# A change to a kernel

A Trainium2 kernel in raw Bass. Each change is traced through the code before it is run; then its result is given, and at the end why.

## The inputs

From the reference program:

~~~python
D_MODEL = 1024
BATCH = 1
SEQ = 512
DEPTH = 1
MEM_LEN = 256
A_HEADS = 8
A_HEAD_DIM = 64
A_WIDTH = A_HEADS * A_HEAD_DIM
MOBA_BLOCK = 256
MOBA_TOPK = 3
Q_BLOCK = 128
G_HEADS = 4
G_WIDTH = D_MODEL - A_WIDTH
G_HEAD_V = G_WIDTH // G_HEADS
G_KEY_WIDTH = G_WIDTH // 2
G_HEAD_K = G_KEY_WIDTH // G_HEADS
G_GATE_RANK = 16
G_GATE_NORM = 16.0
G_CHUNK = 64
MIX_WIDTH = A_WIDTH + G_WIDTH
IN_SPLITS = (A_WIDTH, A_WIDTH, A_WIDTH, G_KEY_WIDTH, G_KEY_WIDTH, G_WIDTH, G_GATE_RANK, G_WIDTH)
IN_COLS = 3 * A_WIDTH + 2 * G_KEY_WIDTH + G_WIDTH + G_GATE_RANK + G_WIDTH
X_HEADS = 4
X_HEAD_DIM = D_MODEL // X_HEADS
D_FF = 4 * D_MODEL
RP_BUCKETS = 32
RP_MAX_DIST = 128
EPS = 1e-6
GMLP_WIDTH = 512
GMLP_GROUPS = 4
GMLP_GROUP_DIM = GMLP_WIDTH // GMLP_GROUPS
CHUNK = 128
ATTN_PATTERNS = ((128, 1), (512, 4), (2048, 16))
N_ATTN_GROUPS = len(ATTN_PATTERNS)
HEADS_PER_GROUP = 4
HEAD_DIM = 128
ATTN_GROUP_WIDTH = HEADS_PER_GROUP * HEAD_DIM
ROPE_DIM = HEAD_DIM // 4
def setup_inputs(seed=0):
    out = dict(first_inputs(seed))
    for name, value in second_inputs(seed + 1).items():
        if name != "x":
            out[name + "_2"] = value
    return out
def setup_inputs(seed=0):
    import zlib
    import numpy as np
    out = dict(_drawn_inputs(seed))
    spreads = {}
    factors = {'norm_xattn': 8.0,
     'norm_mem': 6.001,
     'b_gate_2': 8.0,
     'ln_v_bias_2': 5.854,
     'norm_mlp': 3.855}
    for name, (base, spread) in spreads.items():
        noise = np.random.default_rng([zlib.crc32(name.encode()), seed]).standard_normal(out[name].shape)
        drawn = base * np.exp(spread * noise) if base else spread * noise
        out[name] = __import__('jax').numpy.asarray(drawn.astype(out[name].dtype))
    for name, factor in factors.items():
        out[name] = (out[name] * factor).astype(out[name].dtype)
    return out
~~~

## The kernel

This version passes the check below. Parts that the changes do not touch are left out, as marked.

~~~python
import math
from contextlib import ExitStack
from itertools import chain
import numpy as np
import concourse.bass as bass
from concourse import mybir
F32 = mybir.dt.float32
F32R = mybir.dt.float32r
I32 = mybir.dt.int32
ACT = mybir.ActivationFunctionType
ALU = mybir.AluOpType
AX = mybir.AxisListType
P = 128
T = 512
TT = T // P
D = 1024
KC = D // P
M = 256
# ... lines 19 to 23 left out
FF = 4096
# ... lines 25 to 27 left out
RADIUS = 64
# ... lines 29 to 33 left out
LEVELS = (64, 32, 16, 8, 4, 2, 1)
WORDS = 1024
# ... lines 36 to 44 left out
NCOLS = _at
# ... lines 46 to 50 left out
def stream_groups():
# ... lines 52 to 64 left out
    out += [("w_branch_a_2", 0, 512, 0, D), ("w_branch_b_2", 0, 512, 0, D)]
    out += [("w_out_2", 0, D, 512 * n, 512) for n in range(2)]
    out += mlp("w_up_2", "w_down_2")
    return out
GROUPS = stream_groups()
# ... lines 70 to 78 stand in the diff
class Step:
    def __init__(self, kind, banks, fill, *, n=0, h=0, p=None, out=None, major=None, src=None, dst=None, rows=KC,
                 half=0, first=False, splits=(), ready=None, bank=0, blk=0, mid=None,
                 after=None, tiles=TT, gains=(), chunks=(), row=None, row_n=0, qk_ready=None,
                 of=None, fused=(), units=(), tiles_free=(), held=None, roped=None, packed=None, rstd=None, xn=None, hi=None, xrows=None, smax=None, merged=None, nmax=None, part=None, sum_a=None, sq=None, nth=0, halved=False, mode=None, made=None, splits_lo=None, yg=None, banks_of=(0, TT), mean=None, sq_sum=None, last=False):
        self.kind, self.banks, self.fill = kind, banks, fill
        self.n, self.h, self.p = n, h, p
        self.out, self.major, self.src, self.dst = out, major, src, dst
        self.rows, self.half, self.bank, self.blk, self.mid = rows, half, bank, blk, mid
        self.first, self.splits = first, splits
        self.ready, self.qk_ready, self.after = ready, qk_ready, after
        self.tiles, self.gains, self.chunks, self.row, self.row_n = tiles, gains, chunks, row, row_n
        self.of = of
        self.fused = fused
        self.units, self.tiles_free, self.held = units, tiles_free, held
        self.roped, self.packed, self.rstd, self.xn, self.hi, self.xrows, self.smax, self.merged = (
            roped, packed, rstd, xn, hi, xrows, smax, merged)
        self.part, self.sum_a, self.sq = part, sum_a, sq
        self.nth, self.halved, self.mode, self.made = nth, halved, mode, made
        self.yg, self.banks_of = yg, banks_of
        self.last = last
# ... lines 100 to 102 left out
class Schedule:
# ... lines 104 to 108 left out
        self.n_units, self.slot, self.n_raw, self.n_down = 0, 0, 0, 0
# ... lines 110 to 122 left out
    def count(self, name, n):
        c = [self.counts.get(name, 0), 0]
        self.counts[name] = c[0] + n
        if self.body is not None:
            self.open.append((c, ("count", name)))
        return c
    def add(self, kind, banks=(), counts=(), **more):
        fields = dict(more)
        for name, n in dict(counts).items():
            fields[name] = self.count(name, n)
        st = Step(kind, list(banks), [self.fill(b) for b in banks], **fields)
        (self.items if self.body is None else self.body).append(st)
        return st
# ... lines 136 to 143 left out
        self.slot = (self.slot + 1) % 8
# ... lines 145 to 149 left out
        out, first = [], self.n_units
# ... lines 151 to 178 left out
        elif kind in UNITS:
# ... lines 180 to 183 left out
        self.before = (list(self.fills), dict(self.counts), self.group, self.n_units, self.n_raw, self.n_down)
# ... lines 185 to 205 left out
        for u, slot in zip(self.coming, self.again):
# ... lines 207 to 209 left out
        self.slot = (self.again[-1] + 1) % 8
# ... lines 211 to 216 left out
    def bank_steps(self, out, major, src, rows=KC, banks=4, halves=1, ready=None, blk=0, mid=None, dst=None, p=None,
# ... lines 218 to 225 left out
        steps = halves * banks
        free = [] if g == 0 else [(b, self.fills_of(b)) for b in ((3, 5) if pairs else (self.last_bank,))]
        for i in range(steps):
# ... lines 229 to 259 left out
            st = self.add("gemm", [bank], counts, out=out, major=major, src=src, rows=rows, half=half,
                          first=(b == 0), splits=splits, splits_lo=splits_lo, units=[self.placed(u) for u in self.mine],
                          ready=ready if i == (1 if pairs else steps - 1 if fused else 0) else None, bank=bank, nth=b, halved=halves_ready, blk=blk, mid=mid, dst=dst, p=p,
                          after=after, part=self.count("lo_a", 0))
# ... lines 264 to 288 left out
    def products(self, dst, first=False, last=False):
        g = self.group
        self.group += 1
        self.mine = self.coming
        self.coming = self.units_of(g + 1)
        if self.body is not None and self.group == self.before[2] + 4:
            for u, slot in zip(self.coming, self.again):
                u.slot = slot
        place = {u.slot: j for j, u in enumerate(self.mine)}
        ends = []
        squared = self.count("sq", 0)
        if last:
            sums, held = None, self.count("lo_a", 4)
            self.add("whole", held=held, sq=squared, dst="act")
        else:
# ... lines 304 to 310 stand in the diff
                after = place.get(u.slot, -1)
                if after + 1 == j:
                    splits.append(self.split_of(u, [ends[after]] if after >= 0 else [(3, self.fills_of(3))]))
            ends.append((bank + 1, self.cell(self.fills[bank + 1] + 1, ("bank", bank + 1))))
            yield self.add("product", banks, n=j, dst=dst, first=first, last=last, splits=splits,
                           units=[self.placed(self.mine[j])], held=held, of=ends, sum_a=sums, sq=squared)
        self.last_bank = bank + 1
def at(count, turn, plus=0):
    value, growth = count
    if turn is None or growth == 0:
        return value + plus
    assert value + plus > 0
    return turn * growth + (value + plus)
# ... lines 324 to 332 left out
def make_schedule():
# ... lines 334 to 336 left out
    def go(steps, n):
        for _ in range(n):
            next(steps, None)
# ... lines 340 to 344 left out
        st = s.add("scale", counts={"rstd": 1, "xn": 1}, src=src, n=tt)
# ... lines 346 to 350 left out
    def transposed(tiles, gains, dst, src, of=None):
        chunks = [4, 5, 6, 7, 0, 1, 2, 3] if src == "mix" else list(range(KC))
        st = s.add("turn", range(KC), {"hi": KC}, tiles=tiles, gains=gains, dst=dst, src=src, chunks=chunks,
                   ready=all_out() if src == "mix" else None, of=of)
        return [(chunks.index(c), st.fill[chunks.index(c)], 1) for c in range(KC)]
    def norm(gain, dst, tiles=TT, of=None):
# ... lines 357 to 360 left out
        sq = s.add("square", counts={"sq_sum": 1}, mode=mode, n=tt, half=half, row_n=row_n, made=made, ready=[(st.bank, st.fill[0], 1)])
# ... lines 362 to 366 left out
    def moments(mode, tt, yg=None):
        st = s.add("moments", (), {"rstd": 1}, mode=mode, n=tt, yg=yg, mean=s.added["mix" if mode == "mix" else (mode, tt)])
        s.rstd_at[mode, tt] = st.rstd[0]
    def apply(mode, tt, halves=(0, 1)):
        counts = {"final": {"xn": 1}, "mix": {"xrows": 2}, "last": {}}[mode]
        from_psum = mode == "mix"
        st = s.add("apply", (), counts, mode=mode, n=tt, chunks=halves, rstd=[s.rstd_at[mode, tt], 0],
                   made=None if from_psum else [s.gained[mode, tt], 0], ready=s.gained[mode, tt] if from_psum else None)
# ... lines 375 to 379 left out
        st = s.add("again", (), {"rstd": 1, "sq_sum": 2}, n=tt, xrows=s.applied[tt], mean=s.added["again", tt])
        s.rstd_at["again", tt] = st.rstd[0]
    def gain(tt):
        st = s.add("gain", (), {"xn": 2}, n=tt, rstd=[s.rstd_at["again", tt], 0])
# ... lines 384 to 386 left out
        st = s.add("turn2", (b, b + 1), mode=mode, n=tt, xn=s.scaled_at[tt])
        s.turned[tt] = st
        return filled_by(st)
    def turned(tt, sides=(0, 1), lowered_too=True):
# ... lines 391 to 394 left out
    def lowered(tt, sides=(0, 1)):
# ... lines 396 to 398 left out
        for tt in range(TT):
# ... lines 400 to 403 left out
    def all_out():
        return [(b, s.fills_of(b), 0) for b in range(8)]
    def filled_by(st):
        return [(b, f, 1) for b, f in zip(st.banks, st.fill)]
    def run_mlp(dst, after_last, last):
        def up(after=None):
            s.gemm("up", "T", "act", pairs=True, dst=dst, after=after)
        def down(first=False):
            for _ in s.products(dst, first):
                pass
        sums = s.count("sum_a", 4)
        s.add("parts", held=s.count("lo_a", 7), sum_a=sums, sq=s.count("sq", 0), dst=dst)
        up()
        down(first=True)
        up()
        down()
        s.begin_loop((CHUNKS - 4) // 2)
        for _ in range(2):
# ... lines 422 to 444 stand in the diff
    act_ready = norm("norm_mix", "act", of="opening")
# ... lines 446 to 450 left out
    steps = s.bank_steps("vg", "tok", "act")
# ... lines 452 to 454 left out
    last = len(LEVELS)
    s.levels = {last: s.add("level", SIDE, n=last, qk_ready=qk_ready)}
    go(steps, 4)
    steps = chain(s.bank_steps("rg", "tok", "act"), s.bank_steps("qa", "T", "act"), s.bank_steps("ka", "T", "act"),
                  s.bank_steps("va", "tok", "act", banks_at=(0, 1, 2, 0)))
# ... lines 460 to 471 left out
    for tt in range(MT):
# ... lines 473 to 486 left out
        st = s.add("mem_turn", banks, {"hi": len(chunks)}, chunks=chunks, xn=s.scaled)
# ... lines 488 to 498 left out
    steps = chain(s.bank_steps("kx", "T", "memT", ready=mem_ready, blk=0, banks_at=(0, 1, 0, 1)),
                  s.bank_steps("kx", "T", "memT", blk=1, banks_at=(0, 1, 0, 1)),
                  s.bank_steps("vx", "tok", "memT", banks=2, blk=0), s.bank_steps("vx", "tok", "memT", banks=2, blk=1))
# ... lines 502 to 530 left out
    st = s.add("og_turn", (4, 5, 6, 7), {"hi": 4})
# ... lines 532 to 538 left out
    steps = s.bank_steps("qx", "T", "act", ready=act_ready, blk=0)
# ... lines 540 to 543 left out
    steps = s.bank_steps("qx", "T", "act", blk=1)
# ... lines 545 to 554 left out
    xo = s.ahead(s.bank_steps("add", "tok", "mid", dst="x", blk=0, in_parts=True))
# ... lines 556 to 570 left out
    tile_by_tile(s.bank_steps("add", "tok", "mid", dst="x", blk=1), lambda tt: scale("x", tt, "evac"))
# ... lines 572 to 576 left out
        for dst in ("q", "k"):
            yield from s.bank_steps("rope", "T", "act", halved=halved if dst == "q" else None, of=of, dst=dst, p=p, after=roped[0])
            roped[0] = s.add("rope", counts={"roped": 1, "packed": 0}, dst=dst, p=p).roped
    def first_end(steps):
        turned_at = [None] * TT
        for tt in range(TT):
# ... lines 583 to 598 left out
        of = []
# ... lines 600 to 602 left out
        turned_at[3] = turn2("final", 3)
        turned(3)
        s.add("half", of=of, ready=[], banks_of=(3, 4))
        s.add("row2", counts={"rstd": 1, "xrows": TT}, made=[s.gained["final", 0], 0])
# ... lines 607 to 613 stand in the diff
        v_ready, mine = ready(), roped[0]
        qk_banks = lambda h: (4, 5) if p == 0 else (4 + h % 2,)
        t_banks = (4, 5) if p == 0 else (6,)
        steps = project(p + 1) if p + 1 < PATTERNS else s.bank_steps("v", "tok", "act")
# ... lines 618 to 641 left out
    steps = s.bank_steps("gate", "T", "act", blk=0)
    go(steps, 4)
    s.add("ybsum", ready=attended)
    steps = s.bank_steps("gate", "T", "act", blk=1)
# ... lines 646 to 658 left out
    first = list(s.bank_steps("mix", "tok", "act", ready=merged_ready, blk=0))
    guard("mix", ("sq_mix", first[-1].yg), (4, 8), EPS)
    steps, turned_at = s.bank_steps("mix", "tok", "act", blk=1), []
    for tt in range(TT):
        st = next(steps)
# ... lines 664 to 679 left out
    of = []
    s.add("half", of=of, ready=turned_at[0] + turned_at[1], banks_of=(0, 2))
# ... lines 682 to 688 stand in the diff
            square("last", tt, 0, next(steps), 5)
            if tt >= 1:
                apply("last", tt - 1, (0,) if tt == TT - 1 else (0, 1))
            if tt == TT - 1:
                guard(("last", tt), ("sq_sum", s.first_half), (4 + tt, 5 + tt), EPS)
            square("last", tt, 1, next(steps), 5)
            if tt == TT - 1:
                apply("last", tt - 1, (1,))
# ... lines 697 to 703 stand in the diff
    with ExitStack() as ctx:
        def sem(name):
            return ctx.enter_context(nc.semaphore(name))
        slab_bytes = 212800 + 8 * 1024
        base = -(-nc.sbuf_base // 64) * 64
        ctx.enter_context(nc.sbuf_tensor("slab", [P, slab_bytes], mybir.dt.uint8, align_bytes=64))
        top = [0]
        KB = 1024
        region = {}
# ... lines 713 to 717 left out
        def place(name, where, shape, dtype=F32, skip=0):
            return nc.alloc_sbuf_tensor_at(name, [P] + shape, dtype, offset=base + region[where] + skip)
# ... lines 720 to 722 left out
        w_hi = place("w_hi", "whi", [8, WORDS], F32R)
        w_lo = place("w_lo", "wlo", [8, WORDS], F32R)
        act_hi = place("act_hi", "act", [KC, T], F32R)
        act_lo = place("act_lo", "act", [KC, T], F32R, 16 * KB)
# ... lines 727 to 730 left out
        def const(name, shape, dtype=F32, rows=P):
            n = int(np.prod(shape)) * 4
            t = nc.alloc_sbuf_tensor_at(name, [rows] + shape, dtype, offset=base + region["const"] + cat[0])
# ... lines 734 to 737 left out
        cols = const("cols", [NCOLS])
# ... lines 739 to 743 left out
        phase = cat[0]
# ... lines 745 to 808 left out
        sq = place("sq", "v", [4, T])
        s1, s2, s3, s4 = (place(name, "u", [2, 2 * P], skip=2 * n * KB) for n, name in enumerate(("s1", "s2", "s3", "s4")))
        a_hi = place("a_hi", "mid", [7, 2, 2 * P], F32R)
        a_lo = place("a_lo", "mid", [7, 2, 2 * P], F32R, 14 * KB)
        t2 = place("t2", "mid", [WORDS], skip=28 * KB)
# ... lines 814 to 825 stand in the diff
        qk_b = {"q": [slot(f"q_b{p}", (6, 1, 6)[p], [B_HEADS, T]) for p in range(PATTERNS)],
# ... lines 827 to 841 left out
        h_tok = place("h_tok", "mid", [TT, D])
        waste = place("waste", "mid", [2, D], skip=16 * KB)
        gained = {"final": y, "mix": h_tok, "last": h_tok}
        psum = ctx.enter_context(nc.psum_tensor("banks", [P, 8, 512], F32))
# ... lines 846 to 852 stand in the diff
        raw_in = [sem(f"raw_in{n}") for n in range(RAW)]
# ... lines 854 to 856 left out
        hi_made = sem("hi_made")
# ... lines 858 to 866 stand in the diff
        xn_made = sem("xn_made")
# ... lines 868 to 892 left out
        stored = sem("stored")
# ... lines 894 to 916 left out
        def wait_ready(eng, ready, turn):
            for b, count, plus in ready:
                wait(eng, bank_free[b], at(count, turn, plus))
# ... lines 920 to 938 left out
        def block_sums(eng, st, turn):
            eng.wait_ge(sq_made, at(st.sq, turn))
            wait(eng, lo_a, at(st.held, turn))
            eng.tensor_tensor(s1[:], sq[:, 0:2, low_], sq[:, 2:4, low_], ALU.add).then_inc(sum_a, 1)
            eng.wait_ge(sum_a, at(st.sum_a, turn, 1))
            eng.tensor_tensor(s3[:], sq[:, 0:2, top_], sq[:, 0:2, low_], ALU.subtract).then_inc(sum_a, 1)
            eng.tensor_tensor(s2[:], s1[:], sq[:, 0:2, top_], ALU.subtract).then_inc(sum_a, 1)
            eng.wait_ge(sum_a, at(st.sum_a, turn, 3))
            eng.tensor_tensor(s4[:], sq[:, 2:4, top_], s2[:], ALU.subtract).then_inc(sum_a, 1)
# ... lines 948 to 956 stand in the diff
            if st.out == "kx":
# ... lines 958 to 977 left out
        def _(sp):
# ... lines 979 to 985 left out
            def load(kind, slot, tile, free, turn):
                wait(sp, lo_w, at(free, turn))
                t = at(tile, turn)
                src = a["weights"][t] if isinstance(t, int) else a["weights"][bass.ds(t, 1)].rearrange("o p w -> p (o w)")
# ... lines 990 to 1015 left out
            for tt in range(TT):
# ... lines 1017 to 1030 stand in the diff
                    pe.matmul(psum[:, 7, :], g_both[:, 0, :], g_both[:, 4:8, :].rearrange("q c r -> q (c r)"), start=True, stop=True)
            def begin(bank, count, turn):
                wait(pe, bank_free[bank], at(count, turn))
# ... lines 1034 to 1059 left out
            def contract(st, k, tile, tokens=None):
                slot = st.units[tile][1]
                b, n = st.bank, st.nth
# ... lines 1063 to 1071 stand in the diff
                    act = (act_hi[:, k, :], act_lo[:, k, :])
                w = [x_[:, slot, (k % 2) * 512:(k % 2) * 512 + 512] for x_ in (w_hi, w_lo)]
                start, stop = k == 0, k == st.rows - 1
                if st.major == "T":
                    lhs, wide = [x_[:, n * P:n * P + P] for x_ in w], M if st.src == "memT" else T
# ... lines 1077 to 1084 stand in the diff
                    act = [x_[:, n * P:n * P + P] for x_ in act]
                return product(psum[:, b, :], act, w, start, stop)
# ... lines 1087 to 1110 left out
            def handle(st, turn):
# ... lines 1112 to 1116 left out
                elif k == "half":
                    first, end = st.banks_of
                    half_of(st.of[first:end], 0, st.ready, turn)
                elif k == "turn2":
                    src = h_tok if st.mode == "final" else y
# ... lines 1122 to 1128 left out
                elif k == "product":
                    unit, slot = st.units[0]
                    pe.wait_ge(lo_w, at(unit, turn, 1))
                    pe.wait_ge(lo_a, at(st.held, turn, st.n - 6))
                    for t, b in enumerate(st.banks):
# ... lines 1134 to 1140 stand in the diff
                    for n, tt in [(n, tt) for tt in range(st.tiles) for n in in_turn(tt)]:
                        if st.of == "opening" and n == 0:
# ... lines 1143 to 1148 left out
                        if n == 0 and st.of in (None, "opening"):
                            pe.wait_ge(xn_made, at(st.src, turn, tt + 1))
# ... lines 1151 to 1382 left out
        def _(act):
            step = [0]
            def then(ins):
                step[0] += 1
                ins.then_inc(act_step, 1)
                act.wait_ge(act_step, step[0])
# ... lines 1389 to 1463 left out
            def handle(st, turn):
# ... lines 1465 to 1474 left out
                elif k == "product":
# ... lines 1476 to 1478 left out
                    act.wait_ge(sq_made, at(st.sq, turn))
                    for j in (st.n - 1, st.n) if st.n == 6 else (st.n - 1,):
                        if j >= 0:
                            b, count = st.of[j]
                            act.wait_ge(bank_done[b], at(count, turn))
                            part_hi(st, j, turn)
# ... lines 1485 to 1495 stand in the diff
                    act.wait_ge(sq_made, at(st.sq, turn))
                    for j in range(7):
                        part_hi(st, j, turn)
                elif k == "scale_rms":
                    src, junk = (mem, memn) if st.src == "mem" else (x, y)
# ... lines 1501 to 1513 left out
                elif k == "square":
                    tt, part = st.n, slice(512 * st.half, 512 * st.half + 512)
                    halves = [sumsq[:, 4 + tt:5 + tt], sumsq[:, 8 + tt:9 + tt]]
# ... lines 1517 to 1526 left out
                elif k == "moments":
# ... lines 1528 to 1532 left out
                    first = one(sumsq, 4)
                    if st.mode == "final":
                        first = one(sumsq, 12)
# ... lines 1536 to 1686 left out
        def _(dve):
            step = [0]
            def then(ins):
                step[0] += 1
                ins.then_inc(dve_step, 1)
                dve.wait_ge(dve_step, step[0])
            def split(st, turn):
                for n, slot, kind, raw, load, free in st.splits_lo:
# ... lines 1695 to 1733 stand in the diff
                if plain is not None and not plain[3]:
                    filled()
                    dve.tensor_scalar(plain[0], plain[1], plain[2], None, ALU.mult).then_inc(bank_free[b], 1)
                elif st.out == "vx":
                    part = slice(512 * st.blk, 512 * st.blk + 512)
                    dve.wait_ge(hi_made, at(st.hi, turn, 1))
                    dve.tensor_tensor(vx_lo[:, b, part], psum[:, b, :], vx_hi[:, b, part], ALU.subtract).then_inc(bank_free[b], 1)
                elif st.out == "rg":
                    dve.wait_ge(sig_made, b + 1)
                    dve.tensor_tensor(sg[:, b, :], psum[:, b, :], sg[:, b, :], ALU.mult).then_inc(bank_free[b], 1)
                elif st.out == "add":
                    filled()
                    dst = {"x": x, "y": y}[st.dst]
# ... lines 1747 to 1758 stand in the diff
                    dve.tensor_tensor(sq[:, b, :], sq[:, b, :], sq[:, b, :], ALU.mult).then_inc(sq_made, 1)
                    if st.nth == TT - 1:
# ... lines 1761 to 1764 left out
                elif st.out == "mix":
                    dve.wait_ge(row_in, 16 * 4)
                    dve.wait_ge(sq_mix, at(st.yg, turn, 1))
                    cols_of = slice(512 * st.blk, 512 * st.blk + 512)
                    dve.tensor_tensor(h_tok[:, st.nth, cols_of], psum[:, b, :], row[:, cols_of], ALU.mult).then_inc(bank_free[b], 1)
# ... lines 1770 to 1773 left out
                elif st.out == "merge":
# ... lines 1775 to 1779 left out
                    if (st.half, b) == (1, TT - 1):
                        dve.wait_ge(hi_made, at(st.hi, turn, 1))
                        dve.tensor_tensor(act_lo[:, 4 + b, :], ga, act_hi[:, 4 + b, :], ALU.subtract).then_inc(bank_free[b], 1)
            def handle(st, turn):
                k = st.kind
                if k == "start":
                    split(st, turn)
                    if st.n == 1:
                        dve.wait_ge(glr_hi, 2)
                        for n in range(2):
                            hi, lo = (slice(k * G_RANK, k * G_RANK + G_RANK) for k in (2 * n, 2 * n + 1))
                            dve.tensor_tensor(g_both[:, :, lo], g_raw[:], g_both[:, :, hi], ALU.subtract).then_inc(glr_lo, 1)
                elif k == "gemm":
# ... lines 1793 to 1811 stand in the diff
                    split(st, turn)
                elif k == "parts":
# ... lines 1814 to 1821 stand in the diff
                    dve.wait_ge(rstd_made, at(st.rstd, turn, 1))
                    dve.tensor_scalar(dst[:, tt, :], src[:, tt, :], rstd[:, tt:tt + 1], None, ALU.mult).then_inc(xn_made, 1)
                elif k == "square" and st.half == 0 and (st.mode, st.n) == ("last", TT - 1):
# ... lines 1825 to 1827 left out
                    dve.tensor_tensor(h_tok[:, st.n, 0:512], y[:, st.n, 0:512], row[:, 0:512], ALU.mult).then_inc(xg_first, 1)
                elif k == "square" and st.half == 1:
                    wait_ready(dve, st.ready, turn)
                    dve.wait_ge(row_in, 16 * st.row_n)
                    src = x if st.mode == "final" else y
                    dve.tensor_tensor(gained[st.mode][:, st.n, 512:D], src[:, st.n, 512:D], row[:, 512:D], ALU.mult).then_inc(xg_last, 1)
                    dve.wait_ge(xg_last, at(st.made, turn, 1))
                elif k == "apply":
                    tt, xg = st.n, gained[st.mode]
# ... lines 1837 to 1842 left out
                    if st.mode == "final":
                        dve.wait_ge(row2_in, 16)
                        dve.scalar_tensor_tensor(h_tok[:, tt, :], xg[:, tt, :], r, row2[:], ALU.mult, ALU.mult).then_inc(xn_made, 1)
                    elif st.mode == "mix":
                        dve.wait_ge(x_rows, TT)
                        for half in range(2):
                            part = slice(512 * half, 512 * half + 512)
                            dve.scalar_tensor_tensor(x[:, tt, part], xg[:, tt, part], r, x[:, tt, part], ALU.mult, ALU.add
# ... lines 1851 to 1860 stand in the diff
                    dve.wait_ge({"sq_sum": sq_sum, "sq_mix": sq_mix}[signal], at(count, turn, 1))
# ... lines 1862 to 2132 left out
        def _(pool):
# ... lines 2134 to 2144 left out
            def handle(st, turn):
                k = st.kind
                if k == "tsum":
                    if st.ready is not None:
                        wait_ready(pool, st.ready, turn)
                    first = [4 * c for c in st.held]
# ... lines 2151 to 2155 left out
                    pool.wait_ge(sum_w, at(first, turn, 1))
                    pool.tensor_tensor(t2[:], w_down[:, 3, :], t1[:], ALU.subtract).then_inc(sum_w, 1)
                    pool.tensor_tensor(w_down[:, 1, :], w_down[:, 3, :], w_down[:, 1, :], ALU.subtract).then_inc(sum_w, 1)
                    pool.wait_ge(down_in[2], at(landed_at, turn, 16))
                    pool.wait_ge(sum_w, at(first, turn, 2))
                    pool.tensor_tensor(t4[:], w_down[:, 2, :], t2[:], ALU.subtract).then_inc(sum_w, 1)
                elif k == "sums":
                    block_sums(pool, st, turn)
                elif k == "product" and not st.last:
                    for j in (st.n - 1, st.n) if st.n == 6 else (st.n - 1,):
# ... lines 2166 to 2180 stand in the diff
                        pool.wait_ge(hi_made, at(st.hi, turn, 1))
                        pool.tensor_tensor(act_lo[:, 4 * st.half + b, :], gate[st.half][:, b, :], act_hi[:, 4 * st.half + b, :],
                                           ALU.subtract).then_inc(bank_free[b], 1)
# ... lines 2184 to 2211 left out
                elif k == "load2":
# ... lines 2213 to 2215 left out
                    pool.dma_start(sine[:], a["sine"]).then_inc(b2_in, 16)
                    pool.dma_start(band[:], a["band"]).then_inc(b2_in, 16)
# ... lines 2218 to 2234 stand in the diff
                    if st.n == TT - 1 and st.mode != "last":
                        if st.mode == "mix":
# ... lines 2237 to 2260 left out
                elif k == "stats":
                    wait_ready(pool, st.ready, turn)
                    src, dst = mden[:, st.p].rearrange("q t h s -> q t (h s)"), stat_dram[st.p]
                    if st.p == 0:
                        pool.dma_start(dst.rearrange("(t q) v -> q t v", t=TT), src).then_inc(stat_out, 16)
                    else:
                        pool.dma_start(dst.rearrange("(m r) v -> m r v", r=4), src).then_inc(stat_out, 16)
                elif k == "joint":
# ... lines 2269 to 2271 left out
                    pool.dma_start(share_dram.rearrange("p (q v) -> q p v", q=P), share[:].rearrange("q p t h -> q p (t h)")).then_inc(share_out, 16)
                    pool.wait_ge(share_out, 16)
# ... lines 2274 to 2291 stand in the diff
                c_, e_, l_ = view(cum[:]), view(ex_g[:]), view(lev[n % 2][:])
# ... lines 2293 to 2297 left out
                pool.tensor_tensor(e_[:, :, 0, :], ref, c_[:, :, 0, :], ALU.subtract).then_inc(lev_diff, 1)
                pool.tensor_tensor(e_[:, :, 1, :], c_[:, :, 1, :], ref, ALU.subtract).then_inc(lev_diff, 1)
                if n >= 2:
                    for b, count in zip(s.levels[n - 2].banks, s.levels[n - 2].fill):
                        pool.wait_ge(bank_done[b], at(count, None, 1))
# ... lines 2303 to 2319 left out
    half = ROPE_DIM // 2
# ... lines 2321 to 2338 left out
    for name, r0, rows, c0, n in GROUPS:
# ... lines 2340 to 2348 left out
    up = inputs["w_gate_up"][0]
# ... lines 2350 to 2367 left out
~~~

## The check

Each version is built for the chip and then run in the instruction-level simulator with its race detector on. The run must end, and the outputs must be finite and agree with the reference within bounds. A version can fail by a data race, a semaphore race, a deadlock, NaN or inf, wrong values, a read of memory that it has not written, or a refusal by the build. The simulator fills memory that was never written with NaN and refuses most reads of bytes that still belong to an earlier tile.

## Change 1, to the kernel above

~~~diff
--- before.py
+++ after.py
@@ -70,9 +70,11 @@
 RAW = 2
 def seven(g):
     name, row0 = GROUPS[g][:2]
-    return row0 < {"w_down": FF - 2 * T, "w_down_2": FF - T}.get(name, 0)
+    return row0 < {"w_down": FF - T, "w_down_2": FF - T}.get(name, 0)
 UNITS = ("b11", "b21", "t2", "t1", "t3", "b22", "t4")
-INTO = ("q1", (0, 0), "q6", "q5", "q7", (0, 1), (1, 0))
+INTO = ((0, 0), (0, 0), (0, 1), (1, 1), (1, 1), (0, 1), (1, 0))
+OPENS = (0, 2, 3, 6)
+GOES_ON = (2, 4, 5, 6)
 class Unit:
     def __init__(self, n, slot, source, load):
         self.n, self.slot, self.source, self.load = n, slot, source, load
@@ -304,7 +306,7 @@
             sums = self.add("sums", counts={"sum_a": 4}, sq=squared, held=self.count("lo_a", 0)).sum_a
             held = self.count("lo_a", 7)
         for j in range(7):
-            bank = (4, 6, 0, 2, 4, 6, 2)[j] if last else 4 + 2 * (j % 2)
+            bank = 4 + 2 * (j % 2)
             banks = (bank, bank + 1)
             splits = []
             for u in self.coming:
@@ -422,23 +424,11 @@
             up()
             down()
         s.end_loop()
-        if dst == "x":
-            s.add("whole", held=s.count("lo_a", 1), sq=s.count("sq", 0), dst="parts")
-            up(after="fold")
-            after_last()
-            steps = s.bank_steps("add", "tok", "parts", rows=4, halves=2, dst=dst)
-            go(steps, 1)
-            s.add("whole", held=s.count("lo_a", 4), sq=s.count("sq", 0), dst="act")
-            go(steps, 16)
-            last(s.bank_steps("add", "tok", "act", rows=4, halves=2, dst=dst, by_tile=True))
-        else:
-            up()
-            for st in s.products(dst, last=True):
-                taken = filled_by(st)
-                if st.n == 0:
-                    s.add("unpark", ready=taken, dst=dst)
-                s.add("fold", n=st.n, ready=taken, dst=dst)
-            last(s.bank_steps("add", "tok", "act", rows=4, halves=2, dst=dst, by_tile=True))
+        up()
+        for st in s.products(dst, last=True):
+            pass
+        after_last(filled_by(st))
+        last(s.bank_steps("add", "tok", "act", rows=4, halves=2, dst=dst, by_tile=True))
     for tt in range(TT):
         scale("x", tt, "x")
     s.add("start", n=0, splits=[s.split_of(u, []) for u in s.coming[0:1]])
@@ -607,7 +597,7 @@
         s.project0 = project(0, turned_at[2] + turned_at[3], of)
         go(s.project0, 4)
     s.gemm("up", "T", "act", ready=act_ready, pairs=True)
-    run_mlp("x", lambda: s.add("load2", ready=all_out()), first_end)
+    run_mlp("x", lambda taken: s.add("load2", ready=taken), first_end)
     go(s.project0, 16)
     for p in range(PATTERNS):
         s.gemm("v2", "tok", "act", p=p)
@@ -682,7 +672,6 @@
     turned_at.append(turn2("mix", 3))
     turned(3)
     s.add("half", of=of, ready=[], banks_of=(2, 4))
-    s.add("park", ready=all_out()[4:])
     s.gemm("up", "T", "act", pairs=True, halved=turned_at[2] + turned_at[3], of=of)
     def second_end(steps):
         for tt in range(TT):
@@ -697,7 +686,7 @@
             moments("last", tt)
         next(steps, None)
         apply("last", 3)
-    run_mlp("y", lambda: None, second_end)
+    run_mlp("y", lambda taken: None, second_end)
     return s
 def two_blocks(nc, a, out):
     s = make_schedule()
@@ -814,12 +803,9 @@
         t1 = place("t1", "more", [WORDS])
         t4 = place("t4", "more", [WORDS], skip=4 * KB)
         w_down = nc.alloc_sbuf_tensor_at("w_down", [P, 4, WORDS], F32, offset=base + region["const"] + phase)
-        x_late = nc.alloc_sbuf_tensor_at("x_late", [P, TT, D], F32, offset=base + region["const"] + phase)
         top_, low_ = slice(0, 2 * P), slice(2 * P, T)
         parts = (sq[:, 0:2, top_], sq[:, 2:4, top_], s2[:], s1[:], s3[:], s4[:], sq[:, 2:4, low_])
         part_sums = (0, 0, 3, 1, 2, 4, 0)
-        sums = {dst: place(f"sums_{dst}", where, [4, 2, 512]) for dst, where in (("x", "y"), ("y", "x"))}
-        sums_of = {dst: {f"q{n}": sums[dst][:, k] for k, n in enumerate((1, 6, 5, 7))} for dst in "xy"}
         slot = lambda name, n, shape, skip=0: place(name, *(("y", shape, F32, 8 * KB * n + skip) if n < 2 else
                                                            ("uv"[n - 2], shape, F32, skip) if n < 4 else
                                                            ("mid", shape, F32, 8 * KB * (n - 4) + skip)))
@@ -846,7 +832,6 @@
         bias_dram = nc.dram_tensor("bias_dram", [A_HEADS, REL], F32).ap()
         skew_dram = nc.dram_tensor("skew_dram", [A_HEADS, P, REL], F32).ap()
         stat_dram = nc.dram_tensor("stat_dram", [PATTERNS, T, B_HEADS * 2], F32).ap()
-        x_dram = nc.dram_tensor("x_dram", [P, TT * D], F32).ap()
         share_dram = nc.dram_tensor("share_dram", [PATTERNS, T * B_HEADS], F32).ap()
         bank_done = [sem(f"bank_done{b}") for b in range(8)]
         bank_free = [sem(f"bank_free{b}") for b in range(8)]
@@ -858,9 +843,6 @@
         down_in = [sem(f"down_in{n}") for n in range(4)]
         sum_w = sem("sum_w")
         tile_done = sem("tile_done")
-        fold_made, parked, x_again = sem("fold_made"), sem("parked"), sem("x_again")
-        fold_in = {name: sem(f"fold_{name}") for name in ("x11", "x22_q5", "x22")}
-        q7_made = sem("q7_made")
         sq_made = sem("sq_made")
         hi_a, lo_a, sum_a = sem("hi_a"), sem("lo_a"), sem("sum_a")
         rstd_made = sem("rstd_made")
@@ -948,9 +930,6 @@
         def part_lo(eng, st, j, turn):
             eng.wait_ge(hi_a, at(st.held, turn, j + 1))
             eng.tensor_tensor(a_lo[:, j], parts[j], a_hi[:, j], ALU.subtract).then_inc(lo_a, 1)
-        def quarters(dst):
-            rows_of = {"x": x, "y": y}[dst]
-            return [rows_of[:, 2 * rows:2 * rows + 2, 512 * cols_:512 * cols_ + 512] for rows in range(2) for cols_ in range(2)]
         def copies_of(st):
             b, half = st.nth, st.half
             full = psum[:, st.bank, :]
@@ -1017,14 +996,14 @@
                 for half in range(2):
                     cols_of = slice(512 * half, 512 * half + 512)
                     sp.wait_ge(out_made, 2 * tt + half + 1)
-                    sp.dma_start(out[P * tt:P * tt + P, cols_of], x_late[:, tt, cols_of]).then_inc(stored, 16)
+                    sp.dma_start(out[P * tt:P * tt + P, cols_of], x[:, tt, cols_of]).then_inc(stored, 16)
             sp.wait_ge(stored, 16 * 2 * TT)
         @block.tensor
         def _(pe):
-            def product(out_ap, lhs, rhs, start, stop):
-                pe.matmul(out_ap, lhs[0], rhs[0], start=start, stop=False)
-                pe.matmul(out_ap, lhs[0], rhs[1], start=False, stop=False)
-                return pe.matmul(out_ap, lhs[1], rhs[0], start=False, stop=stop)
+            def product(out_ap, lhs, rhs, start, stop, goes_on=False):
+                pe.matmul(out_ap, lhs[0], rhs[0], start=start, stop=False, skip_group_check=goes_on)
+                pe.matmul(out_ap, lhs[0], rhs[1], start=False, stop=False, skip_group_check=goes_on)
+                return pe.matmul(out_ap, lhs[1], rhs[0], start=False, stop=stop, skip_group_check=goes_on)
             def warm(n):
                 pe.wait_ge(pad_made, 2)
                 for _ in range(n):
@@ -1063,9 +1042,6 @@
                 if st.src == "mid":
                     m = k // 4 if st.mid is None else st.mid
                     act = (mid_hi[m][:, k % 4, :], mid_lo[m][:, k % 4, :])
-                elif st.src == "parts":
-                    m = ((0, 1), (2, 6))[n // 2][k // 2]
-                    act = [x_[:, m, k % 2, n % 2 * P:n % 2 * P + P] for x_ in (a_hi, a_lo)]
                 elif st.src == "memT":
                     act = (mem_hi[:, k, :], mem_lo[:, k, :])
                 else:
@@ -1077,8 +1053,6 @@
                     if tokens is not None:
                         return product(psum[:, b, tokens], lhs, [x_[:, tokens] for x_ in act], start, stop)
                     return product(psum[:, b, 0:wide], lhs, act, start, stop)
-                if st.src == "parts":
-                    return product(psum[:, b, :], act, w, start, stop)
                 if st.out == "v2" and st.p > 0:
                     act = [x_.rearrange("q (m r) -> q r m", r=4)[:, n, :] for x_ in act]
                 else:
@@ -1134,7 +1108,8 @@
                         begin(b, st.fill[t], turn)
                         for c in range(2):
                             mm = product(psum[:, b, :], [x_[:, st.n, c, t * P:t * P + P] for x_ in (a_hi, a_lo)],
-                                         [x_[:, slot, c * 512:c * 512 + 512] for x_ in (w_hi, w_lo)], c == 0, c == 1)
+                                         [x_[:, slot, c * 512:c * 512 + 512] for x_ in (w_hi, w_lo)],
+                                         c == 0 and st.n not in GOES_ON, c == 1, goes_on=True)
                         mm.then_inc(bank_done[b], 1)
                 elif k == "turn":
                     in_turn = lambda tt: (0, 1, 2, 4, 5, 6, 7, 3) if tt == 0 else range(KC)
@@ -1485,11 +1460,8 @@
                 elif k == "whole":
                     act.wait_ge(sq_made, at(st.sq, turn))
                     act.wait_ge(lo_a, at(st.held, turn))
-                    if st.dst == "parts":
-                        act.activation(a_hi[:, 2], sq[:, 0:2, low_], ACT.Copy).then_inc(hi_a, 1)
-                    else:
-                        for c in range(4):
-                            act.activation(act_hi[:, c, :], sq[:, c, :], ACT.Copy).then_inc(hi_a, 1)
+                    for c in range(4):
+                        act.activation(act_hi[:, c, :], sq[:, c, :], ACT.Copy).then_inc(hi_a, 1)
                 elif k == "split":
                     split(st, turn)
                 elif k == "parts":
@@ -1695,39 +1667,10 @@
                     split_waits(dve, free, turn)
                     dve.wait_ge(hi_w, at(n, turn, 1))
                     dve.tensor_tensor(w_lo[:, slot, :], landed(kind, raw), w_hi[:, slot, :], ALU.subtract).then_inc(lo_w, 1)
-            def fold(st):
-                q, (x11, x12, x21, x22) = sums_of[st.dst], quarters(st.dst)
-                if st.n > 0:
-                    wait_ready(dve, st.ready, None)
-                if st.n == 2:
-                    then(dve.tensor_tensor(q["q6"], q["q6"], q["q1"], ALU.add))
-                elif st.n == 4:
-                    dve.tensor_tensor(q["q7"], q["q7"], q["q6"], ALU.add).then_inc(q7_made, 1)
-                    dve.wait_ge(q7_made, 1)
-                elif st.n == 5:
-                    then(dve.tensor_tensor(x12, x12, q["q6"], ALU.add))
-                    then(dve.tensor_tensor(x12, x12, q["q5"], ALU.add))
-            def fold_late(dst):
-                x21 = quarters(dst)[2]
-                then(dve.tensor_tensor(x21, x21, sums_of[dst]["q7"], ALU.add))
-            def fold_x(st):
-                q = sums_of[st.dst]
-                x11, x12, x21, x22 = quarters(st.dst)
-                dve.tensor_tensor(x11, x11, q["q1"], ALU.add)
-                then(dve.tensor_tensor(q["q6"], q["q6"], q["q1"], ALU.add))
-                dve.tensor_tensor(x12, x12, q["q6"], ALU.add)
-                then(dve.tensor_tensor(q["q7"], q["q7"], q["q6"], ALU.add))
-                then(dve.tensor_tensor(x21, x21, q["q7"], ALU.add))
-                then(dve.tensor_tensor(q["q7"], q["q7"], q["q5"], ALU.add))
-                dve.tensor_tensor(x22, x22, q["q7"], ALU.add)
-                dve.tensor_tensor(x12, x12, q["q5"], ALU.add).then_inc(fold_made, 1)
-                dve.wait_ge(fold_made, 1)
             def gemm(st, turn):
                 late = st.out == "merge" or st.out == "up" and st.nth == TT - 1
                 if not late:
                     split(st, turn)
-                if st.after == "fold" and st.bank == 0:
-                    fold_x(st)
                 b = st.bank
                 filled = lambda: wait(dve, bank_done[b], at(st.fill[0], turn, 1))
                 plain = copies_of(st)
@@ -1747,12 +1690,7 @@
                     col0 = 512 * (st.half if st.rows == 4 else st.blk)
                     if st.after == "x_back":
                         dve.wait_ge(x_back[st.nth], 16)
-                    if st.rows == 4 and st.dst == "y":
-                        for name in {(0, 0): ("x11",), (2, 1): ("x22_q5", "x22")}.get((st.nth, st.half), ()):
-                            dve.wait_ge(fold_in[name], 16)
                     part = dst[:, st.nth, col0:col0 + 512]
-                    if st.rows == 4 and st.dst == "y" and (st.nth, st.half) == (2, 0):
-                        fold_late(st.dst)
                     dve.tensor_tensor(part, psum[:, b, :], part, ALU.add).then_inc(bank_free[b], 1)
                 elif st.out == "up":
                     dve.wait_ge(bank_free[b], at(st.fill[0], turn, 1))
@@ -1793,19 +1731,16 @@
                     gemm(st, turn)
                 elif k == "split":
                     split(st, turn)
-                elif k == "fold":
-                    fold(st)
                 elif k == "product":
                     dst = {"x": x, "y": y}[st.dst]
+                    if st.n > 0 and INTO[st.n] == INTO[st.n - 1]:
+                        b, count = st.of[st.n - 1]
+                        dve.wait_ge(bank_free[b], at(count, turn))
                     for t, b in enumerate(st.banks):
                         dve.wait_ge(bank_done[b], at(st.fill[t], turn, 1))
-                        kept = INTO[st.n] in sums_of[st.dst]
-                        if kept:
-                            part = sums_of[st.dst][INTO[st.n]][:, t, :]
-                        else:
-                            rows, cols = INTO[st.n]
-                            part = dst[:, 2 * rows + t, 512 * cols:512 * cols + 512]
-                        if st.first and (kept or st.dst == "y"):
+                        rows, cols = INTO[st.n]
+                        part = dst[:, 2 * rows + t, 512 * cols:512 * cols + 512]
+                        if st.first and st.dst == "y" and st.n in OPENS:
                             dve.tensor_copy(part, psum[:, b, :]).then_inc(bank_free[b], 1)
                         else:
                             dve.tensor_tensor(part, psum[:, b, :], part, ALU.add).then_inc(bank_free[b], 1)
@@ -1814,8 +1749,6 @@
                     block_sums(dve, st, turn)
                     for j in range(7):
                         part_lo(dve, st, j, turn)
-                    if st.dst == "y":
-                        dve.wait_ge(parked, 16)
                 elif k == "scale":
                     src, dst = (mem, memn) if st.src == "mem" else (x, y)
                     tt = st.n
@@ -1851,10 +1784,9 @@
                                                      ).then_inc(x_rows, 1)
                         dve.wait_ge(x_rows, at(st.xrows, turn, 2))
                     else:
-                        dve.wait_ge(x_again, 16)
                         for half in st.chunks:
                             part = slice(512 * half, 512 * half + 512)
-                            dve.scalar_tensor_tensor(x_late[:, tt, part], xg[:, tt, part], r, x_late[:, tt, part], ALU.mult, ALU.add
+                            dve.scalar_tensor_tensor(x[:, tt, part], xg[:, tt, part], r, x[:, tt, part], ALU.mult, ALU.add
                                                      ).then_inc(out_made, 1)
                 elif k == "guard":
                     signal, count = st.made
@@ -2166,15 +2098,9 @@
                         if j >= 0:
                             part_lo(pool, st, j, turn)
                 elif k == "whole":
-                    pool.wait_ge(hi_a, at(st.held, turn, 1))
-                    if st.dst == "parts":
-                        pool.tensor_tensor(a_lo[:, 2], sq[:, 0:2, low_], a_hi[:, 2], ALU.subtract).then_inc(lo_a, 1)
-                    else:
-                        for c in range(4):
-                            pool.wait_ge(hi_a, at(st.held, turn, c + 1))
-                            pool.tensor_tensor(act_lo[:, c, :], sq[:, c, :], act_hi[:, c, :], ALU.subtract).then_inc(lo_a, 1)
-                elif k == "fold":
-                    fold_by_dma(st)
+                    for c in range(4):
+                        pool.wait_ge(hi_a, at(st.held, turn, c + 1))
+                        pool.tensor_tensor(act_lo[:, c, :], sq[:, c, :], act_hi[:, c, :], ALU.subtract).then_inc(lo_a, 1)
                 elif k == "gemm":
                     if st.out == "merge" and (st.half, st.bank) != (1, TT - 1):
                         b = st.bank
@@ -2218,17 +2144,9 @@
                     pool.dma_start(own[:], a["own"]).then_inc(b2_in, 16)
                     pool.dma_start(ws_t[:], a["w_spatial_t"]).then_inc(ws_in, 16)
                     pool.dma_start(bs_row[:].rearrange("q g t -> q (g t)"), a["b_spatial_2"].partition_broadcast(P)).then_inc(ws_in, 16)
-                elif k == "park":
-                    wait_ready(pool, st.ready, turn)
-                    pool.dma_start(x_dram, x[:].rearrange("q t d -> q (t d)")).then_inc(parked, 16)
-                elif k == "unpark" and st.dst == "y":
-                    wait_ready(pool, st.ready, turn)
-                    pool.dma_start(x_late[:].rearrange("q t d -> q (t d)"), x_dram).then_inc(x_again, 16)
                 elif k == "square" and st.half == 0 and (st.mode, st.n) != ("last", TT - 1):
                     wait_ready(pool, st.ready, turn)
                     pool.wait_ge(row_in, 16 * st.row_n)
-                    if st.mode == "final":
-                        pool.wait_ge(fold_made, 1)
                     src = x if st.mode == "final" else y
                     pool.tensor_tensor(gained[st.mode][:, st.n, 0:512], src[:, st.n, 0:512], row[:, 0:512], ALU.mult).then_inc(xg_first, 1)
                 elif k == "apply":
@@ -2274,18 +2192,6 @@
                     wait_ready(pool, st.ready, turn)
                     for p in range(PATTERNS):
                         pool.dma_start(wide[p][:].rearrange("q t h -> q (t h)"), share_dram[p].partition_broadcast(P)).then_inc(wide_in[p], 16)
-            def fold_by_dma(st):
-                q, (x11, x12, x21, x22) = sums_of[st.dst], quarters(st.dst)
-                if st.n in (1, 3):
-                    wait_ready(pool, st.ready, None)
-                if st.n == 1:
-                    pool.dma_start(x11, q["q1"], accum_op=ALU.add).then_inc(fold_in["x11"], 16)
-                elif st.n == 3:
-                    pool.dma_start(x22, q["q5"]).then_inc(fold_in["x22_q5"], 16)
-                elif st.n == 4:
-                    pool.wait_ge(q7_made, 1)
-                    pool.wait_ge(fold_in["x22_q5"], 16)
-                    pool.dma_start(x22, q["q7"], accum_op=ALU.add).then_inc(fold_in["x22"], 16)
             def level(n, st):
                 size = LEVELS[n]
                 view = lambda ap: ap.rearrange("q c (b s l) -> q (c b) s l", s=2, l=size)
~~~

### Trace

1. The diff, hunk by hunk.
   - `seven`: the limit for `w_down` becomes `FF - T`. `INTO` changes, and `OPENS` and `GOES_ON` are new.
   - `products`: banks are always `4 + 2 * (j % 2)`.
   - `run_mlp`: one tail for both blocks; `fold`, `unpark` and the `parts` gemms go.
   - `load2` takes `ready=taken`; `park` goes.
   - `x_late`, `sums`, `x_dram`, `quarters` and the fold semaphores go; the last store reads `x`.
   - PE: `product` gains `goes_on`; `start` is withheld for `GOES_ON`; the `"parts"` source goes.
   - ACT and Pool `whole`: only the `act` form stays.
   - DVE: fold functions go; evacuation gains a wait on `bank_free`; copies go by `OPENS`; the `parked`, `fold_in` and `x_again` waits go; `apply` writes `x`.
   - Pool: `fold_made`, `park`, `unpark` and `fold_by_dma` go.

2. Do the group counts agree with `FF - T`? FF = 4096 and T = 512 give 8 chunks. Ups: one before `run_mlp`, two before the loop, two trips of two, one after: 1 + 2 + 4 + 1 = 8. Downs by products: first, second, four in the loop, last = 7. The `add` gemm with `rows=4` takes the eighth. `row0 < 3584` holds for 0, 512, ..., 3072, seven groups. This agrees, and it is the count that block 2 already had.

3. Is the algebra right with sums left in PSUM? The units are b11, b21, t2, t1, t3, b22, t4; call the products m0 to m6. Even j uses banks 4 and 5, odd j uses 6 and 7.
   - j=0 opens bank 4: m0, added to (0,0). j=1 opens bank 6: m1, added to (0,0).
   - j=2 goes on in bank 4: m0+m2, to (0,1). j=3 opens bank 6: m3, to (1,1).
   - j=4 goes on in bank 4: m0+m2+m4, to (1,1). j=5 goes on in bank 6: m3+m5, to (0,1).
   - j=6 goes on in bank 4: m0+m2+m4+m6, to (1,0).
   
   The old fold gave x11 = q1 + m1, x12 = q1 + q6 + q5 + m5, x21 = q1 + q6 + q7 + m6, x22 = q1 + q6 + q7 + q5. With q1 = m0, q6 = m2, q5 = m3 and q7 = m4, all four agree.

4. Do the written bits allow this? `c == 0 and st.n not in GOES_ON` starts at j = 0, 1, 3 only. The start clears the bank's bits, as the Trainium skill's PSUM page states, and every later matmul without it adds over the same 512 columns and 128 partitions. No other PE work stands between the products of one call, and a DVE read does not change the bits. The next call starts banks 4 and 6 afresh. The sum closes.

5. Could PE add into a bank while DVE still reads it? `begin(b, st.fill[t], turn)` waits for `bank_free[b]` of the previous fill before each product. For j=2, bank 4, that is the evacuation of j=0. DVE reads after `dve.wait_ge(bank_done[b], at(st.fill[t], turn, 1))`. Closed for every j.

6. Same-engine read after write on DVE: adjacent targets are n = 0,1 and n = 3,4. For both, `dve.wait_ge(bank_free[b], at(count, turn))` uses `st.of[n-1]`, which is the odd bank, incremented by the second of the two evacuations. DVE is FIFO, and the passing `fold_x` relies on a later instruction's completion covering an earlier one. For (0,1), n = 2 and 5: the wait at n = 4 is for n = 3 and so covers n = 2. Across calls, n=5 to the next n=2 is covered by the wait at the next n=1.

7. First writes: with `dst == "y"`, `OPENS` (0, 2, 3, 6) are the first visits to (0,0), (0,1), (1,1), (1,0). Each copies, so no unwritten y enters. For x the residual is already there and every product adds. n = 1, 4, 5 add onto copied data. No NaN enters here.

8. What did the removed folds order? `fold` made DVE wait on its own `bank_free` for products 1 to 6. After the last product, the `add` gemm reads the same rows. (0,0), last written at n=1, and (1,1), written at n=4, are covered: n=6's `bank_done[4]` and `bank_done[5]` follow PE's `begin`, which waited for n=4's evacuations. (1,0) is first read at tile 2, after `square` half 1 of tile 0, where `wait_ready(dve, st.ready, turn)` covers all of it.

9. That leaves tile 0, half 1, in (0,1), written at n=5. Before its add stand n=5 second half, n=6 twice and the add of half 0. An explicit wait covers it if the PE step for that half begins on a bank of 4 to 7; on banks 0 to 3 the printed lines show none. The `by_tile` bank choice (lines 229 to 259) is left out. The VectorE page says that one intervening DVE op removed the stale read it measured, so wrong data is unlikely; a strict race detector is the remaining risk. This stays open rather than found.

10. Does `whole` overwrite `act_hi` while the last up reads it? ACT waits `sq_made` at the full count, which follows all four up banks, hence PE's reads of `act`. Pool waits `hi_a` at c+1 before each low part. The removed first wait was the same as c = 0. The count of 4 matches `s.count("lo_a", 4)` in `products`. For x the PE wait `at(st.held, turn, st.n - 6)` asks for part n of the previous seven, as for y.

11. `load2` earlier waited on all banks. It now waits on `bank_free` 4 and 5 of the last product. That product follows every split from `w_down` and every read of `a_hi`, since PE is in order and needs all seven `lo_w`. The old position already preceded the `act` form of `whole`, so the destinations already coexisted with `sq` and `act`. The addresses of `sine` and `band` are left out, but the printed order is no weaker for the down path.

12. Is x intact for `apply("last")`? The second block used x for scratch only through `sums_y`, now gone. Apply "mix" writes x with `x_rows` waits. Nothing printed writes x during the second MLP, so `park` and `x_again` have no work left. The store waits `out_made`, raised by the writes of x.

13. `square` for "final" on Pool lost `fold_made`. It reads x after `wait_ready(pool, st.ready)`, the `bank_free` of the add that wrote that part, and writes y, where no sums live now. Closed.

14. Build: no memory is added. `skip_group_check` is set on all products. All printed uses of the removed names are removed too.

15. Weighing: algebra, bits, counts and waits agree. The riskiest access is DVE's add on tile 0 half 1 after n=5, whose covering wait depends on an unseen bank choice. The accumulation itself is closed by `begin`. A pass is the forecast, with a data race as the main alternative.

Verdict before the run: it passes the check (chance of passing: 73 in 100).

### Result

The version failed with a data race.

~~~text
RaceCondition: Single-core race (core 0)
READ(x_tok_49) without proper synchronization with prior op WRITE(x_tok_49) which is DVE instruction #579, but this READ is only synchronized with DVE instructions through #578.
Prior Instruction I-12334 : DVE TensorTensor wait:S[bank_done6]>=46 out=[dt.float32@x_tok_49_set+512:[[4096, 128], [1, 512]]] in=[dt.float32@banks_set+3072:[[4096, 128], [1, 512]], dt.float32@x_tok_49_set+512:[[4096, 128], [1, 512]]] op=AluOpType.add  update:S[bank_free6]++1
Current Instruction I-12347 : DVE TensorTensor wait:S[bank_done1]>=32 out=[dt.float32@x_tok_49_set+512:[[4096, 128], [1, 512]]] in=[dt.float32@banks_set+512:[[4096, 128], [1, 512]], dt.float32@x_tok_49_set+512:[[4096, 128], [1, 512]]] op=AluOpType.add  update:S[bank_free1]++1
~~~

## Trying a fix

Step 9 found this: write #579 (`bank_done6` at 46) is product n=5 into (0,1), and the bank 1 add reads it, synchronized only through #578. DVE must wait for its own evacuations; waiting on the last one, after n=6, also covers (1,0) and both blocks.

~~~diff
--- before.py
+++ after.py
@@ -1745,4 +1745,6 @@
                         else:
                             dve.tensor_tensor(part, psum[:, b, :], part, ALU.add).then_inc(bank_free[b], 1)
+                    if st.last and st.n == 6:
+                        dve.wait_ge(bank_free[st.banks[1]], at(st.fill[1], turn, 1))
                     split(st, turn)
                 elif k == "parts":
~~~

The wait names the second evacuation of n=6 in bank 5, so by DVE's order every product write stands before the tail adds. Its count is one past the fill, as in the `up` branch, and the next increment of that semaphore follows the wait in DVE's order or PE's `begin`. No deadlock is expected, since the counted increment needs only earlier work. A later fault in `load2` or in the reuse of x and y may still be hidden. Chance of passing: 77 in 100.

The patched version passed the check.

The run confirms that the wait on `bank_free` for product 6's second bank removes the reported race and that no further fault shows in the check; the patched version was not run on a chip. It cures the fault with a real semaphore and keeps the whole change. It gives up DVE's freedom to start its next instruction before product 6's evacuations complete. The wait's separate need for (1,0) was not tested alone.

## Why change 1 failed

The rule is the checker's: DVE program order alone does not synchronize a DVE read with an earlier DVE write. The VectorE page likewise says that DRAIN does not make such a read safe, but it measured that one intervening DVE op removes the staleness. At least four stand between here (`split` may add more), so likely only the checker objects (not run on a chip).

In the passing kernel, `fold_x` ended with `dve.wait_ge(fold_made, 1)`, and the y `fold` used `then` after its additions to `x12`.

The trace in hindsight. Step 9 reached the exact access and then left it open: "An explicit wait covers it if the PE step for that half begins on a bank of 4 to 7". It answered the checker's question with the VectorE page's intervening-op measurement, though it named the strict detector as a risk. The printed lines do not give the bank of that step, so they could not supply the cover; the message shows bank 1.

Step 8 undercounted the removed waits. It listed `fold`'s `bank_free` waits but not `dve.wait_ge(fold_made, 1)`, which followed `fold_x`'s last write of `x12`, nor the `then` calls. Step 13 treated `fold_made` only on Pool. Listing DVE's waits would have shown that x12 lost its cover and that nothing printed replaced it; the patched version supplies that cover after product 6.

The change's own `dve.wait_ge(bank_free[b], at(count, turn))` also showed that a DVE write and reread needs a wait or an explicit drain. Step 15's "waits agree" contradicted step 9. The accumulation algebra of steps 3 and 4 stands.

To carry over. When a change removes a block that ended in a wait on the engine's own increments, take each buffer's last write by that engine and find the semaphore wait that covers it before the same engine's next read. For this checker, intervening instructions on the queue do not count.
